# A change to a kernel

A Trainium2 kernel in Tile. Each change is traced through the code before it is run; then its result is given, and at the end why.

## The inputs

From the reference program:

~~~python
D_MODEL = 1024
BATCH = 1
SEQ = 256
DEPTH = 1
HEAD_DIM = 64
DA_HEADS = 4
DA_QK = DA_HEADS * 2 * HEAD_DIM
DA_V = DA_HEADS * 2 * HEAD_DIM
NA_HEADS = 8
NA_W = NA_HEADS * HEAD_DIM
GRID_W = 64
NA_ROWS = 8
NA_COLS = 16
Q_BLOCK = 128
D_FF = int(math.ceil(8 * D_MODEL / 3 / 256) * 256)
IN_COLS = 2 * DA_QK + DA_V + 3 * NA_W + 2 * D_MODEL
EPS = 1e-6
NEG = -1e30
MLA_HEADS = 8
MLA_NOPE_DIM = 64
MLA_ROPE_DIM = 32
MLA_QK_DIM = MLA_NOPE_DIM + MLA_ROPE_DIM
MLA_V_DIM = 64
MLA_WIDTH = MLA_HEADS * MLA_V_DIM
MLA_Q_RANK = 384
MLA_KV_RANK = 256
ROPE_THETA = 10000.0
GLA_HEADS = 4
GLA_DV = D_MODEL // 2
GLA_DK = GLA_DV // 2
GLA_HEAD_K = GLA_DK // GLA_HEADS
GLA_HEAD_V = GLA_DV // GLA_HEADS
GLA_GATE_RANK = 16
GLA_GATE_TAU = 16.0
GLA_CHUNK = 64
D_FF_2 = -(-8 * D_MODEL // (3 * 256)) * 256
NORM_EPS = 1e-6
IN_SIZES = (MLA_Q_RANK, MLA_KV_RANK, MLA_ROPE_DIM,
            GLA_DK, GLA_DK, GLA_DV, GLA_GATE_RANK, GLA_DV,
            D_MODEL, D_MODEL)
def setup_inputs(seed=0):
    out = dict(first_inputs(seed))
    for name, value in second_inputs(seed + 1).items():
        if name != "x":
            out[name + "_2"] = value
    return out
def setup_inputs(seed=0):
    import zlib
    import numpy as np
    out = dict(_drawn_inputs(seed))
    spreads = {}
    factors = {'subln_w': 3.056,
     'rpb': 2.714,
     'post_mix_w': 2.982,
     'pre_ffn_w': 3.124,
     'post_ffn_w': 4.538,
     'ln_mix_2': 6.456,
     'mla_norm_cq_2': 8.0,
     'mla_norm_ckv_2': 8.0,
     'gla_b_gate_2': 6.942,
     'gla_norm_2': 8.0,
     'ln_ffn_2': 16.566,
     'final_norm_2': 8.075}
    for name, (base, spread) in spreads.items():
        noise = np.random.default_rng([zlib.crc32(name.encode()), seed]).standard_normal(out[name].shape)
        drawn = base * np.exp(spread * noise) if base else spread * noise
        out[name] = __import__('jax').numpy.asarray(drawn.astype(out[name].dtype))
    for name, factor in factors.items():
        out[name] = (out[name] * factor).astype(out[name].dtype)
    return out
~~~

## The kernel

This version passes the check below. Parts that the changes do not touch are left out, as marked.

~~~python
from contextlib import ExitStack
import numpy as np
import concourse.bass as bass
import concourse.tile as tile
from concourse import mybir
from concourse.masks import make_identity
F32 = mybir.dt.float32
F32R = mybir.dt.float32r
BF16 = mybir.dt.bfloat16
I32 = mybir.dt.int32
U8 = mybir.dt.uint8
AF = mybir.ActivationFunctionType
ALU = mybir.AluOpType
AX = mybir.AxisListType
P = 128
D = 1024
S = 256
KD = D // P
EPS = 1e-6
NEG = -1e30
NFF = 11
P2 = 100
PR = 100
CH = 2048
LEVELS = (32, 16, 8, 4, 2, 1)
INV_FREQ = (
    1.0, 0.5623413324356079, 0.3162277638912201, 0.17782793939113617,
    0.10000000149011612, 0.05623412877321243, 0.03162277862429619, 0.017782794311642647,
    0.009999999776482582, 0.005623413249850273, 0.003162277862429619, 0.0017782794311642647,
    0.0010000000474974513, 0.000562341301701963, 0.0003162277862429619, 0.00017782794020604342,
)
def constants():
    p = np.arange(P)
    s = np.arange(S)
    dist = np.stack([-np.abs(t * P + p[:, None] - s[None, :]) for t in range(2)], axis=1)
# ... lines 36 to 45 left out
    for h in (64,) + LEVELS:
        same = (i // (2 * h)) == (j // (2 * h))
        masks.append(same & ((i // h) % 2 == 1) & ((j // h) % 2 == 0))
    masks.append(i == j)
    levels = np.stack(masks, axis=1).reshape(P, 8 * P)
    return {
# ... lines 52 to 57 left out
def body(tc, I, out, probe=None):
    nc = tc.nc
    V, A, G, T = nc.vector, nc.scalar, nc.gpsimd, nc.tensor
    ctx = ExitStack()
    with ctx:
        cst = ctx.enter_context(tc.tile_pool(name="cst", bufs=1))
        wp = ctx.enter_context(tc.tile_pool(name="wp", bufs=3))
        sb = ctx.enter_context(tc.tile_pool(name="sb", bufs=1))
        sm = ctx.enter_context(tc.tile_pool(name="sm", bufs=4))
        pp = ctx.enter_context(tc.tile_pool(name="pp", bufs=8, space=bass.MemoryType.PSUM))
        ctx.enter_context(tc.manual_schedule(engines={mybir.EngineType.PE}))
        uid = [0]
        def nm(s):
            uid[0] += 1
            return f"{s}_{uid[0]}"
        def bank():
            return pp.tile([P, 512], F32, tag="ps", name=nm("ps"))
        def acc():
            return bank(), bank()
        def small(shape, dt=F32):
            return sm.tile(list(shape), dt, tag=f"s{shape[-1]}_{len(shape)}", name=nm("s"), bufs=12 if shape[-1] == 1 else 6)
        def const(name, shape, dt=F32, bcast=False):
            t = cst.tile(list(shape), dt, tag=name, name=name)
            G.dma_start(out=t, in_=I[name].to_broadcast(list(shape)) if bcast else I[name])
            return t
        norm_w = {}
        def load_norm(name, src, eng=G):
            w = sb.tile([P, D], F32, tag="normw", name=nm("normw"), bufs=2)
            eng.dma_start(out=w, in_=src.to_broadcast([P, D]))
            norm_w[name] = w
        x = []
        for t in range(2):
            x.append(sb.tile([P, D], F32, tag="x", name=nm("x"), bufs=2))
        def load_x(t):
            for c in range(0, D, 512):
                nc.sync.dma_start(out=x[t][:, c:c + 512], in_=I["x"][0, t * P:(t + 1) * P, c:c + 512])
        load_x(0)
        load_norm("pre_mix", I["pre_mix_w"], nc.sync)
        one = cst.tile([P, 1], F32, tag="one", name="one")
        G.memset(one, 1.0)
        eps = cst.tile([P, 1], F32, tag="eps", name="eps")
        G.memset(eps, EPS)
        ident = cst.tile([P, P], F32, tag="ident", name="ident")
        make_identity(nc, ident)
        rows = cst.tile([32, P], F32, tag="rows", name="rows")
# ... lines 103 to 108 left out
        for name, r0, n in layout:
            G.dma_start(out=rows[r0:r0 + n, :], in_=I[name].rearrange("o (r p) -> (o r) p", p=P))
            col_of[name] = r0
        cols = cst.tile([P, 32], F32, tag="cols", name="cols")
        halfcols = cst.tile([P, 32], F32, tag="halfcols", name="halfcols")
        subln = cst.tile([P, 1], F32, tag="subln", name="subln")
        def col(name, k=0):
            c = col_of[name] + k
            return cols[:, c:c + 1]
        def make_cols():
            cp = bank()
            T.transpose(cp[:, :32], rows, ident[:32, :32])
            V.tensor_copy(cols, cp[:, :32])
            V.tensor_scalar(out=halfcols, in0=cols, scalar1=0.5, scalar2=None, op0=ALU.mult)
            V.tensor_scalar(out=subln, in0=col("subln_w"), scalar1=1.0 - (0.8 - 0.6), scalar2=None, op0=ALU.mult)
        dist = const("c_dist", [P, 2, S])
        colmask = const("c_colmask", [P, 64])
        lv = sb.tile([P, 4, 64], F32, tag="ropet", name="lv")
        for i, name in enumerate(("lambda_q1", "lambda_k1", "lambda_q2", "lambda_k2")):
            G.dma_start(out=lv[:, i, :], in_=I[name].to_broadcast([P, 64]))
        neglam = cst.tile([P, 1], F32, tag="neglam", name="neglam")
        def make_lambda():
            lprod = cst.tile([P, 2, 64], F32, tag="lprod", name="lprod")
            lsum = cst.tile([P, 2], F32, tag="lsum", name="lsum")
            lexp = cst.tile([P, 2], F32, tag="lexp", name="lexp")
            for i in range(2):
                tc.keep_in_program_order(
                    V.tensor_tensor(lprod[:, i, :], lv[:, 2 * i, :], lv[:, 2 * i + 1, :], op=ALU.mult))
            V.tensor_reduce(out=lsum, in_=lprod, op=ALU.add, axis=AX.X)
            tc.keep_in_program_order(A.activation(out=lexp, in_=lsum, func=AF.Exp))
            V.tensor_tensor(neglam, lexp[:, 1:2], lexp[:, 0:1], op=ALU.subtract)
            V.tensor_scalar(out=neglam, in0=neglam, scalar1=0.8 - 0.6, scalar2=None, op0=ALU.subtract)
        rpb = I["rpb_r"]
        na_bias = []
        for hd, (tag, bufs) in enumerate([("at", 3)] * 3 + [("sog", 2)] * 2 + [("gq", 1), ("gk", 1), ("bc", 1)]):
            bias = sb.tile([P, 6, 64], F32, tag=tag, name=nm("nab"), bufs=bufs)
            for s in range(2):
                src = bass.AP(tensor=rpb.tensor, offset=hd * 465 + (5 - s) * 31 + 15 - 63, ap=[[1, 64], [31, 6], [1, 64]])
                G.dma_start(out=bias[s * 64:(s + 1) * 64], in_=src)
            na_bias.append(bias)
        for bias in na_bias:
            G.tensor_tensor(out=bias, in0=bias, in1=colmask.unsqueeze(1).to_broadcast([P, 6, 64]), op=ALU.add)
        load_norm("post_mix", I["post_mix_w"])
        rope_c = cst.tile([P, 2, 32], F32, tag="rope_c", name="rope_c")
        rope_s = cst.tile([P, 2, 32], F32, tag="rope_s", name="rope_s")
        levels = cst.tile([P, 8, P], U8, tag="levels", name="levels")
        late = {}
        def load_second():
            late["causal"] = const("c_causal", [P, S])
            late["inv"] = const("c_inv", [P, 16], bcast=True)
            late["pos"] = cst.tile([P, 2], I32, tag="pos", name="pos")
            G.dma_start(out=late["pos"], in_=I["positions_2"].rearrange("o (t p) -> p (o t)", p=P))
            late["w2"] = cst.tile([16, S], F32, tag="w2", name="w2")
            G.dma_start(out=late["w2"], in_=I["gla_w_gate2_2"][0])
            late["levels"] = sb.tile([P, 8 * P], F32, tag="xn", name="levels_f", bufs=2)
            G.dma_start(out=late["levels"], in_=I["c_levels"])
        def make_second():
            tc.keep_in_program_order(V.tensor_copy(levels.rearrange("p l i -> p (l i)"), late["levels"]))
            posf = cst.tile([P, 2], F32, tag="posf", name="posf")
            tc.keep_in_program_order(V.tensor_copy(posf, late["pos"]))
            halfpi = cst.tile([P, 1], F32, tag="halfpi", name="halfpi")
            G.memset(halfpi, float(np.pi / 2))
            ang = cst.tile([P, 2, 16], F32, tag="ang", name="ang")
            turns = cst.tile([P, 2, 16], F32, tag="turns", name="turns")
            step = cst.tile([P, 2, 16], F32, tag="step", name="step")
# ... lines 174 to 176 left out
            V.tensor_scalar(out=turns, in0=turns, scalar1=12582912.0, scalar2=None, op0=ALU.add)
            V.tensor_scalar(out=turns, in0=turns, scalar1=12582912.0, scalar2=None, op0=ALU.subtract)
            rest = 2 * np.pi
            for i in range(4):
                if i < 3:
                    e = np.floor(np.log2(rest)) - 7
                    part = float(np.floor(rest / 2.0 ** e) * 2.0 ** e)
                else:
                    part = float(np.float32(rest))
                rest -= part
                V.tensor_scalar(out=step, in0=turns, scalar1=part, scalar2=None, op0=ALU.mult)
                V.tensor_tensor(ang, ang, step, op=ALU.subtract)
            pi32 = float(np.nextafter(np.float32(np.pi), np.float32(0)))
            V.tensor_scalar(out=ang, in0=ang, scalar1=pi32, scalar2=-pi32, op0=ALU.min, op1=ALU.max)
            A.activation(out=rope_s[:, :, 16:32], in_=ang, func=AF.Sin)
            V.tensor_scalar(out=rope_s[:, :, 0:16], in0=rope_s[:, :, 16:32], scalar1=-1.0, scalar2=None, op0=ALU.mult)
            A.activation(out=step, in_=ang, func=AF.Abs)
            A.activation(out=rope_c[:, :, 0:16], in_=step, func=AF.Sin, scale=-1.0, bias=halfpi)
            V.tensor_copy(rope_c[:, :, 16:32], rope_c[:, :, 0:16])
        def weights(w, r0, nk, c0, n, cut, slots=None, by=None, pin=False, apart=False):
            hi_op, lo_eng = by or (A.copy, V)
            kept = tc.keep_in_program_order if pin else lambda i: i
            raw = wp.tile([P, CH], F32, tag="raw", name=nm("raw"), bufs=3)
            rv = raw[:, :nk * n].rearrange("p (k c) -> p k c", k=nk)
            ld = nk // 2 if apart else nk
            for k in range(0, nk, ld):
                nc.sync.dma_start(out=rv[:, k:k + ld, :], in_=w[0, r0 + k * P:r0 + (k + ld) * P, c0:c0 + n].rearrange(
                    "(k p) c -> p k c", p=P))
            if slots == "misc":
                tags = (("at", 3),) * 3 + (("sog", 2),) * 2 + (("gq", 1), ("gk", 1), ("bc", 1))
                rooms = [sb.tile([P, 512], F32R, tag=tag, name=nm("wm"), bufs=bufs) for tag, bufs in tags]
                for j in range(4):
                    rp = raw[:, j * 512:(j + 1) * 512]
                    kept(hi_op(rooms[j], rp))
                    kept(lo_eng.tensor_tensor(out=rooms[4 + j], in0=rp, in1=rooms[j].bitcast(F32), op=ALU.subtract))
                return lambda e, i, c, width: rooms[4 * e + 2 * i + c // 512]
            parts = []
            step = (nk + 1) // 2 if cut == "k" else n // 2 if cut == "c" else nk
            for o in range(0, n if cut == "c" else nk, step):
                if cut == "c":
                    rp = rv[:, :, o:o + step]
                else:
                    rp = rv[:, o:min(o + step, nk), :]
                kp, np_ = rp.shape[1], rp.shape[2]
                slot = slots[len(parts)] if slots else "w"
                if slot == "w":
                    pr = [wp.tile([P, CH // 2], F32R, tag=f"w{e}", name=nm(f"w{e}"), bufs=4) for e in "hl"]
                elif slot == "qk":
                    pr = [sb.tile([P, CH // 2], F32R, tag="qk", name=nm(f"w{e}"), bufs=4) for e in "hl"]
                else:
                    both = sb.tile([P, 2, CH // 2], F32R, tag=slot, name=nm("wb"), bufs=2 if slot == "soft" else 1)
                    pr = [both[:, 0], both[:, 1]]
                pr = [q[:, :kp * np_].rearrange("p (k c) -> p k c", k=kp) for q in pr]
                kept(hi_op(pr[0], rp))
                kept(lo_eng.tensor_tensor(out=pr[1], in0=rp, in1=pr[0].bitcast(F32), op=ALU.subtract))
                parts.append(pr)
            def get(e, i, c, width):
                if cut == "c":
                    return parts[c // step][e][:, i, c % step:c % step + width]
                return parts[i // step][e][:, i % step, c:c + width]
            return get
        def split(dst, src, sl, scale=None):
            hi, lo = dst
            if scale is None:
                A.copy(sl(hi), src)
                V.tensor_tensor(sl(lo), src, sl(hi).bitcast(F32), op=ALU.subtract)
            else:
                A.activation(out=sl(hi), in_=src, func=AF.Copy, scale=scale)
                V.scalar_tensor_tensor(out=sl(lo), in0=src, scalar=scale, in1=sl(hi).bitcast(F32),
                                       op0=ALU.mult, op1=ALU.subtract)
        def pair(k, tag, bufs=1, both=False):
            if both:
                t = sb.tile([P, 2, k, S], F32R, tag=tag, name=nm(tag), bufs=bufs)
                return t[:, 0], t[:, 1]
            one_tag = bufs > 2
            return tuple(sb.tile([P, k, S], F32R, tag=tag if one_tag else tag + e, name=nm(tag), bufs=bufs) for e in "hl")
        def passes(ks):
            return [(i, k, 0, b) for i, k in ks for b in range(2)] + [(i, k, 1, 0) for i, k in ks]
        def feat(o, w, c, x, ks, first=True, last=True):
            n = 0
            for i, k, a, b in passes(ks):
                T.matmul(o, w(a, i, c, P), x[b][:, k, :],
                         start=first and n == 0, stop=last and n == 3 * len(ks) - 1)
                n += 1
        def tok(o, x, t, w, c, n, ks, first=True, last=True):
            m = 0
            for i, k, a, b in passes(ks):
                T.matmul(o, x[a][:, k, t * P:(t + 1) * P], w(b, i, c, n),
                             start=first and m == 0, stop=last and m == 3 * len(ks) - 1)
                m += 1
        kk = [(k, k) for k in range(KD)]
        def newton(sd, vm):
            r0, q, r = small([P, 1]), small([P, 1]), small([P, 1])
            V.reciprocal(r0, sd)
            V.scalar_tensor_tensor(out=q, in0=r0, scalar=r0, in1=vm, op0=ALU.mult, op1=ALU.mult)
            V.scalar_tensor_tensor(out=r, in0=q, scalar=1.5, in1=r0, op0=ALU.add, op1=ALU.mult)
            return r
        def rstd_row(src, n):
            ss, sd, vm = small([P, 1]), small([P, 1]), small([P, 1])
            scr = sb.tile([P, 512], BF16, tag="scr", name=nm("scr"), bufs=1)
            A.activation(out=scr[:, :n], in_=src, func=AF.Square, accum_out=ss)
            A.activation(out=sd, in_=ss, func=AF.Sqrt, scale=1.0 / n, bias=eps)
            V.tensor_scalar(out=vm, in0=ss, scalar1=-0.5 / n, scalar2=-0.5 * EPS, op0=ALU.mult, op1=ALU.add)
            return newton(sd, vm)
        def square_sums(ss, src, width, n):
            scr = sb.tile([P, width, n], F32, tag="scr", name=nm("scr"), bufs=1)
            A.activation(out=scr.rearrange("p h e -> p (h e)"), in_=src, func=AF.Square)
            V.tensor_reduce(out=ss, in_=scr, op=ALU.add, axis=AX.X)
        def rsqrt(ss, width, n):
# ... lines 286 to 299 left out
            return y
        def transposed(srcs, t, dst, k0, scale=None, part=P, cuts=False):
            step = 2 if cuts else len(srcs)
            for o in range(0, len(srcs), step):
                b = bank()
                n = min(step, len(srcs) - o)
                for j in range(n):
                    T.transpose(b[:part, j * P:(j + 1) * P], srcs[o + j], ident)
                split(dst, b[:part, :n * P].rearrange("p (j q) -> p j q", j=n),
                      lambda d: d[:part, k0 + o:k0 + o + n, t * P:(t + 1) * P], scale)
        def scaled_rstd(dst, src, w, n):
            sa, sc = small([P, 1]), small([P, 1])
            b0, bm, vm = small([P, 1]), small([P, 1]), small([P, 1])
            sd = small([P, 1])
            for a, acc_ in zip(src, (sa, sc)):
                scr = sb.tile([P, 512], BF16, tag="scr", name=nm("scr"), bufs=1)
                A.activation(out=scr, in_=a, func=AF.Square, accum_out=acc_)
            V.tensor_tensor(dst[0], src[0], w[0], op=ALU.mult)
            V.tensor_scalar(out=b0, in0=sa, scalar1=1.0 / n, scalar2=EPS, op0=ALU.mult, op1=ALU.add)
            V.tensor_scalar(out=bm, in0=sa, scalar1=-0.5 / n, scalar2=-0.5 * EPS, op0=ALU.mult, op1=ALU.add)
            V.tensor_tensor(dst[1], src[1], w[1], op=ALU.mult)
            A.activation(out=sd, in_=sc, func=AF.Sqrt, scale=1.0 / n, bias=b0)
            V.scalar_tensor_tensor(out=vm, in0=sc, scalar=-0.5 / n, in1=bm, op0=ALU.mult, op1=ALU.add)
            return newton(sd, vm)
        def halves(a):
            return [a[:, 0:512], a[:, 512:1024]]
        def norm_to(xt, w, t, dst):
            xn = sb.tile([P, D], F32, tag="xn", name=nm("xn"), bufs=2)
            r = scaled_rstd(halves(xn), halves(xt), halves(w), D)
            for g, a in enumerate(halves(xn)):
                V.tensor_scalar(out=a, in0=a, scalar1=r, scalar2=None, op0=ALU.mult)
                transposed([a[:, j * P:(j + 1) * P] for j in range(4)], t, dst, 4 * g, cuts=g == 0)
        def first_norm(xt, w, t, dst):
            sa, sc, b0, sd, ss, vm = (small([P, 1]) for _ in range(6))
            for a, acc_ in zip(halves(xt), (sa, sc)):
                scr = sb.tile([P, 512], BF16, tag="scr", name=nm("scr"), bufs=1)
                A.activation(out=scr, in_=a, func=AF.Square, accum_out=acc_)
            V.tensor_scalar(out=b0, in0=sa, scalar1=1.0 / D, scalar2=EPS, op0=ALU.mult, op1=ALU.add)
            A.activation(out=sd, in_=sc, func=AF.Sqrt, scale=1.0 / D, bias=b0)
            V.tensor_scalar(out=vm, in0=sc, scalar1=1.0 / D, scalar2=b0, op0=ALU.mult, op1=ALU.add)
            V.tensor_scalar(out=vm, in0=vm, scalar1=-0.5, scalar2=None, op0=ALU.mult)
            r = newton(sd, vm)
            xn = sb.tile([P, D], F32, tag="xn", name=nm("xn"), bufs=2)
            for g, (a, b, c) in enumerate(zip(halves(xn), halves(xt), halves(w))):
                V.scalar_tensor_tensor(out=a, in0=b, scalar=r, in1=c, op0=ALU.mult, op1=ALU.mult)
                transposed([a[:, j * P:(j + 1) * P] for j in range(4)], t, dst, 4 * g, cuts=g == 0)
        def add_normed(o, w, xt):
            on = sb.tile([P, D], F32, tag="xn", name=nm("xn"), bufs=2)
            r = scaled_rstd(halves(on), o, halves(w), D)
            for a, b in zip(halves(on), halves(xt)):
                V.scalar_tensor_tensor(out=b, in0=a, scalar=r, in1=b, op0=ALU.mult, op1=ALU.add)
            return xt
        def add_plain(o, xt):
            for g, b in enumerate(halves(xt)):
                V.tensor_tensor(b, o[g], b, op=ALU.add)
            return xt
        root = cst.tile([P, 1], F32, tag="root", name="root")
        def ready_root(after):
            A.activation(out=root, in_=after, func=AF.Square)
            A.activation(out=root, in_=root, func=AF.Sqrt)
        def down(accs, x, w, first, last, tiles=(0, 1)):
            for t in tiles:
                for h in range(2):
                    tok(accs[t][h], x, t, w, h * 512, 512, [(0, 0), (1, 1)], first, last)
        DOWN_SLOTS = (("gate0", "gate1"), ("soft", "soft"), ("qk", "qk"))
        def finish(accs, pend):
            n = len(pend) - 1
            order = [(0, h, i) for i in range(n + 1) for h in range(2)] + [(1, 0, 0), (1, 1, 0)]
            order += [(1, h, i) for h in range(2) for i in range(1, n + 1)]
            for t, h, i in order:
                a, d = pend[i]
                tok(accs[t][h], a, t, d, h * 512, 512, [(0, 0), (1, 1)], False, i == n)
        BY = ((A.copy, V), (A.copy, G))
        BX = ((A.copy, V), (V.tensor_copy, G))
        def start_weights(w, c0, n):
            return [weights(w, 512 * q, 4, c0, n, "k", by=BX[q], pin=True) for q in range(2)]
        def next_weights(w, c0, n):
            return [weights(w, 512 * q, 4, c0, n, "k", (s, s), by=BY[q], pin=True)
                    for q, s in enumerate(("qk", "soft"))]
        def ffn(prep, wg, wu, wd, hooks={}):
            h = pair(KD, "h")
            accs = []
            ah = sb.tile([P, 4, S], F32R, tag="va", name=nm("ah"))
            al = sb.tile([P, 4, S], F32R, tag="vb", name=nm("al"))
            g = start_weights(wg, 0, 512)
            def down_weights(i):
                return weights(wd, i * S, 2, 0, D, "k", "misc" if i == NFF - 1 else DOWN_SLOTS[i % 3], pin=i < 2)
            sils, gu = [], []
            for t in range(2):
                prep(t, h)
                if not t:
                    u = next_weights(wu, 0, 512)
                gu.append((bank(), bank()))
                for o, w in zip(gu[t], (g, u)):
                    for q in range(2):
                        tok(o, h, t, w[q], 0, 512, [(i, 4 * q + i) for i in range(4)], q == 0, q == 1)
            for gb, ub in gu:
                sil = sb.tile([P, 512], F32, tag="sil", name=nm("sil"), bufs=3)
                tc.keep_in_program_order(A.activation(out=sil, in_=gb, func=AF.Silu))
                V.tensor_tensor(sil, sil, ub, op=ALU.mult)
                sils.append(sil)
            pend = [((ah[:, 2 * i:2 * i + 2], al[:, 2 * i:2 * i + 2]), i) for i in range(2)]
            for i in range(2, NFF):
                if i in hooks:
                    hooks[i]()
                g = weights(wg, 0, KD, i * S, S, "c")
                u = weights(wu, 0, KD, i * S, S, "c")
                gb, ub = bank(), bank()
                for o, w in ((gb, g), (ub, u)):
                    for c in range(2):
                        feat(o[:, c * S:(c + 1) * S], w, c * P, h, kk)
                    if i == 2 and o is gb:
                        for t in range(2):
                            transposed([sils[t][:, j * P:(j + 1) * P] for j in range(4)], t, (ah, al), 0)
                if i < NFF - 2:
                    if not accs:
                        accs = [acc(), acc()]
                    for a, j in pend:
                        down(accs, a, down_weights(j), first=j == 0, last=False)
                    pend = []
                sil = sb.tile([P, 512], F32, tag="sil", name=nm("sil"), bufs=3)
                with tc.high_priority(offset=P2):
                    A.activation(out=sil, in_=gb, func=AF.Silu)
                    V.tensor_tensor(sil, sil, ub, op=ALU.mult)
                if i == NFF - 3:
                    a = (sb.tile([P, 2, S], F32R, tag="va", name=nm("ah")), sb.tile([P, 2, S], F32R, tag="vb", name=nm("al")))
                else:
                    a = pair(2, "act", bufs=2)
                with tc.high_priority(offset=P2):
                    split(a, sil.rearrange("p (k q) -> p k q", k=2), lambda d: d)
                pend.append((a, i))
            ready_root(a[0].bitcast(F32)[:, 0, 0:1])
            finish(accs, [(a, down_weights(j)) for a, j in pend])
            return accs
        pool_of_work = []
        def fill(n):
            while n and pool_of_work:
                try:
                    next(pool_of_work[0])
                    n -= 1
                except StopIteration:
                    pool_of_work.pop(0)
        def proj_feat(w, c0, n, x, evac):
            ahead = weights(w, 0, KD, c0, S, "c")
            for c in range(c0, c0 + n, S):
                wt = ahead
                if c + S < c0 + n:
                    ahead = weights(w, 0, KD, c + S, S, "c")
                b = bank()
                for j in range(2):
                    feat(b[:, j * S:(j + 1) * S], wt, j * P, x, kk)
                    if j == 1:
                        evac((c - c0) // P, b)
                    yield
        def proj_tok(w, c0, n, x, accs, half):
            for g in range(2):
                wt = weights(w, 4 * P * g, 4, c0, n, "k")
                for t in range(2):
                    tok(accs[t][half][:, :n], x, t, wt, 0, n, [(i, 4 * g + i) for i in range(4)],
                        first=g == 0, last=g == 1)
                    yield
        def run(gen):
            for _ in gen:
                pass
        A.activation(out=root, in_=one, func=AF.Sqrt)
        w_in = I["w_in"]
        h = pair(KD, "h")
        accv = [[bank(), None], [bank(), None]]
        wv = [weights(w_in, 0, 4, 1024, 512, "k", apart=True)]
        load_x(1)
        wv.append(weights(w_in, 512, 4, 1024, 512, "k", apart=True))
        for t in range(2):
            first_norm(x[t], norm_w["pre_mix"], t, h)
            for q in range(2):
                tok(accv[t][0], h, t, wv[q], 0, 512, [(i, 4 * q + i) for i in range(4)], q == 0, q == 1)
        if probe:
            probe("h", h[0].bitcast(F32)); probe("h_l", h[1].bitcast(F32))
        qk = {}
        for name in ("qa", "ka", "qb", "kb"):
            qk[name] = sb.tile([P, 4, S], F32, tag="qk", name=name, bufs=4)
        slopes = [2.0 ** (-2.0 * (i + 1)) for i in range(4)]
        def evac_qa(c, b):
            for j in range(2):
                V.tensor_scalar(out=qk["qa"][:, c + j, :], in0=b[:, j * S:(j + 1) * S],
                                scalar1=0.125 / slopes[c + j], scalar2=None, op0=ALU.mult)
        def evac_to(name, scale):
            def f(c, b):
                V.tensor_scalar(out=qk[name][:, c:c + 2, :], in0=b.rearrange("p (k q) -> p k q", k=2),
                                scalar1=scale, scalar2=None, op0=ALU.mult)
            return f
        run(proj_feat(w_in, 0, 512, h, evac_qa))
        make_cols()
        run(proj_feat(w_in, 512, 512, h, evac_to("ka", 1.0)))
        for t in range(2):
            accv[t][1] = bank()
        run(proj_tok(w_in, 2560, 512, h, accv, 1))
        va = sb.tile([P, 2, 512], F32, tag="va", name="va")
        vb = sb.tile([P, 2, 512], F32, tag="vb", name="vb")
        for t in range(2):
            A.copy(va[:, t, :], accv[t][0])
        make_lambda()
        slope_t = cst.tile([P, 4, 2], F32, tag="slope_t", name="slope_t")
# ... lines 502 to 504 left out
        def diff_scores(t):
            e = sb.tile([P, 4, 2, S], F32, tag="soft", name=nm("soft"), bufs=2)
            m = small([P, 4, 2])
            for hp in range(2):
                for c in range(2):
                    b = bank()
                    for j in range(2):
                        T.matmul(b[:, j * S:(j + 1) * S], qk["qa"][c * 64:(c + 1) * 64, 2 * hp + j, t * P:(t + 1) * P],
                                 qk["ka"][c * 64:(c + 1) * 64, 2 * hp + j, :], start=True, stop=True)
                    for j in range(2):
                        hd = 2 * hp + j
# ... lines 516 to 521 left out
            for hd in range(4):
                for c in range(2):
                    A.activation(out=e[:, hd, c, :], in_=e[:, hd, c, :], func=AF.Exp, scale=slopes[hd],
                                 bias=nm_[:, hd, c:c + 1], accum_out=l[:, hd, c:c + 1])
            rl = small([P, 4, 2])
# ... lines 527 to 534 left out
        def blocks(srcs):
            b = bank()
            for j, s in enumerate(srcs):
                T.transpose(b[:, j * P:(j + 1) * P], s, ident)
            pt = sb.tile([P, 512], F32, tag="pt", name=nm("pt"), bufs=3)
            A.copy(pt, b)
            return pt
        def diff_values(t):
# ... lines 543 to 552 left out
            on = sb.tile([P, 4, P], F32, tag="on", name=nm("on"), bufs=2)
# ... lines 554 to 561 left out
        def near_scores(heads):
            if not eb:
                for _ in range(2):
                    eb.append(sb.tile([P, 8, S], F32, tag="soft", name=nm("soft"), bufs=2))
# ... lines 566 to 579 left out
        def exps(e, m, scale):
            nm_ = small([P, 8])
            V.tensor_scalar(out=nm_, in0=m, scalar1=-scale, scalar2=None, op0=ALU.mult)
            l = small([P, 8])
            for hd in range(8):
                A.activation(out=e[:, hd, :], in_=e[:, hd, :], func=AF.Exp, scale=scale,
                             bias=nm_[:, hd:hd + 1], accum_out=l[:, hd:hd + 1])
            r = small([P, 8])
            V.reciprocal(r, l)
            return r
        def values(e, r, nkt, v):
# ... lines 591 to 593 left out
            def step(hg):
                pts[hg] = blocks([e[:, (4 * hg + j) // nkt, (4 * hg + j) % nkt * P:((4 * hg + j) % nkt + 1) * P]
                                  for j in range(4)])
            def use(hg):
                for j in range(4):
                    hd, kt = (4 * hg + j) // nkt, (4 * hg + j) % nkt
                    T.matmul(o[:, hd * 64:(hd + 1) * 64], pts[hg][:, j * P:(j + 1) * P],
                             v(kt, hd), start=kt == 0, stop=kt == nkt - 1)
# ... lines 602 to 610 left out
            on = sb.tile([P, 4, P], F32, tag="on", name=nm("on"), bufs=2)
# ... lines 612 to 614 left out
        def spread(on, t, y, scale=None):
            transposed([on[:, j, :] for j in range(4)], t, y, 0, scale)
        gates = [sb.tile([P, KD, S], F32, tag=f"gate{i}", name=f"gate{i}") for i in range(2)]
        def evac_gate(i, bias, gates):
            k0 = col_of["b_gate"] + i * KD
            def f(c, b):
                if bias:
                    for j in range(2):
                        A.activation(out=gates[i][:, c + j, :], in_=b[:, j * S:(j + 1) * S], func=AF.Tanh,
                                     scale=0.5, bias=halfcols[:, k0 + c + j:k0 + c + j + 1])
                else:
                    A.activation(out=gates[i][:, c:c + 2, :], in_=b.rearrange("p (k q) -> p k q", k=2),
                                 func=AF.Tanh, scale=0.5)
            return f
# ... lines 629 to 665 left out
        def merge(wa, wb, wo, xa, xb, gates):
# ... lines 667 to 670 left out
            for cc in range(2):
                a, bw = ahead
                for pr in range(2):
# ... lines 674 to 676 left out
                    for i, (o, w, y) in enumerate(((ab, a, xa), (bb, bw, xb))):
# ... lines 678 to 681 left out
                        mi = sb.tile([P, 512], F32, tag="sil", name=nm("mg"), bufs=3)
# ... lines 683 to 686 left out
                    mp = pair(2, "act", bufs=2) if k < 6 else (
                        sb.tile([P, 2, S], F32R, tag="va", name=nm("ah")), sb.tile([P, 2, S], F32R, tag="vb", name=nm("al")))
# ... lines 689 to 702 left out
        def after_mix(t, h):
            with tc.high_priority(offset=PR):
                add_normed(accs[t], norm_w["post_mix"], x[t])
                norm_to(x[t], norm_w["pre_ffn"], t, h)
            if probe:
                probe(f"x1_{t}", x[t])
# ... lines 709 to 711 left out
        w_in = I["w_in_2"]
# ... lines 713 to 729 left out
        kr = cst.tile([P, 2, 32], F32, tag="kr", name="kr")
        krt = cst.tile([P, 2, 32], F32, tag="krt", name="krt")
        def rope(dst, tmp, src, t, heads):
            ct = rope_c[:, t, :].unsqueeze(1).to_broadcast([P, heads, 32])
            s1 = rope_s[:, t, 0:16].unsqueeze(1).to_broadcast([P, heads, 16])
            s2 = rope_s[:, t, 16:32].unsqueeze(1).to_broadcast([P, heads, 16])
            V.tensor_tensor(tmp, src, ct, op=ALU.mult)
            V.tensor_tensor(dst[:, :, 0:16], src[:, :, 16:32], s1, op=ALU.mult)
            V.tensor_tensor(dst[:, :, 16:32], src[:, :, 0:16], s2, op=ALU.mult)
            V.tensor_tensor(dst, dst, tmp, op=ALU.add)
        gq = sb.tile([P, 2, S], F32, tag="gq", name="gq")
        gk = sb.tile([P, 2, S], F32, tag="gk", name="gk")
        def evac_g(dst, scale):
            def f(c, b):
                V.tensor_scalar(out=dst.rearrange("p k q -> p (k q)"), in0=b, scalar1=scale, scalar2=None, op0=ALU.mult)
            return f
        gates = [sb.tile([P, KD, S], F32, tag=f"gate{i}", name=f"gate2{i}") for i in range(2)]
# ... lines 747 to 750 left out
        def low_rank(t):
            cs = sb.tile([P, D], F32, tag="xn", name=nm("xn"), bufs=2)
            r = rstd_row(accc[t][0][:, :384], 384)
            V.tensor_scalar(out=cs[:, :384], in0=accc[t][0][:, :384], scalar1=r, scalar2=None, op0=ALU.mult)
            r = rstd_row(accc[t][1][:, :256], 256)
            V.tensor_scalar(out=cs[:, 384:640], in0=accc[t][1][:, :256], scalar1=r, scalar2=None, op0=ALU.mult)
            return cs
        def low_rank_T(t, cs):
            for dst, name, n, c0 in ((cqT, "mla_norm_cq_2", 3, 0), (ckvT, "mla_norm_ckv_2", 2, 384)):
                b = bank()
                for k in range(n):
                    T.transpose(b[:, k * P:(k + 1) * P], cs[:, c0 + k * P:c0 + (k + 1) * P], ident)
                for k in range(n):
                    split(dst, b[:, k * P:(k + 1) * P], lambda d: d[:, k, t * P:(t + 1) * P], col(name, k))
# ... lines 765 to 773 left out
        qc = sb.tile([P, 2, 8, 96], F32, tag="soft", name="qc", bufs=2)
        kc = sb.tile([P, 2, 8, 96], F32, tag="soft", name="kc", bufs=2)
        vc = sb.tile([P, 2, 8, 64], F32, tag="va", name="vc")
        for g in range(2):
            wt = weights(I["mla_w_uq_2"], 0, 3, g * 384, 384, "k")
            for t in range(2):
# ... lines 780 to 783 left out
                tmp = sb.tile([P, 4, 32], F32, tag="ropet", name=nm("ropet"))
# ... lines 785 to 787 left out
        for t in range(2):
            for g in range(2):
                tok(acck[t][g], ckvT, t, wt, g * 512, 512, [(k, k) for k in range(2)])
            for g in range(2):
                src = acck[t][g].rearrange("p (h d) -> p h d", h=4)
                A.copy(kc[:, t, 4 * g:4 * g + 4, 0:64], src[:, :, 0:64])
                V.tensor_copy(vc[:, t, 4 * g:4 * g + 4, :], src[:, :, 64:128])
            G.tensor_copy(kc[:, t, :, 64:96], kr[:, t:t + 1, :].to_broadcast([P, 8, 32]))
        accg = [acc(), acc()]
        run(proj_tok(w_in, 1696, 264, h, accg, 0))
        glr = cst.tile([P, 2, 16], F32, tag="glr", name="glr")
        for t in range(2):
            V.tensor_copy(glr[:, t, :], accg[t][0][:, 0:16])
        run(proj_tok(w_in, 1960, 264, h, accg, 1))
        sog = [sb.tile([P, 512], F32, tag="sog", name=nm("sog"), bufs=2) for _ in range(2)]
        for t in range(2):
            for a, b in ((sog[t][:, 0:248], accg[t][0][:, 16:264]), (sog[t][:, 248:512], accg[t][1][:, 0:264])):
                A.activation(out=a, in_=b, func=AF.Tanh, scale=0.5)
                V.scalar_tensor_tensor(out=a, in0=a, scalar=1.0, in1=b, op0=ALU.add, op1=ALU.mult)
        qT = [sb.tile([P, 4, S], F32, tag="qk", name=nm("qT"), bufs=4) for _ in range(2)]
        kT = [sb.tile([P, 4, S], F32, tag="qk", name=nm("kT"), bufs=4) for _ in range(2)]
        def heads_T(t):
            for src, dst in ((qc[:, t], qT), (kc[:, t], kT)):
                for g in range(2):
                    b = bank()
                    for j in range(4):
                        T.transpose(b[:96, j * P:(j + 1) * P], src[:, 4 * g + j, :], ident)
                    (A.copy if g else V.tensor_copy)(dst[g][:96, :, t * P:(t + 1) * P],
                                                     b[:96, :].rearrange("p (j q) -> p j q", j=4))
        heads_T(0)
        b = bank()
        for t in range(2):
            T.transpose(b[:16, t * P:(t + 1) * P], glr[:, t, :], ident)
        glrT = cst.tile([16, S], F32, tag="glrT", name="glrT")
        V.tensor_copy(glrT, b[:16, :S])
        heads_T(1)
        zb = bank()
        for j in range(2):
            T.matmul(zb[:, j * S:(j + 1) * S], late["w2"][:, j * P:(j + 1) * P], glrT, start=True, stop=True)
        za = sb.tile([P, 2, S], F32, tag="sil", name="za", bufs=3)
        zn = sb.tile([P, 2, S], F32, tag="sil", name="zn", bufs=3)
        for j in range(2):
            V.tensor_scalar(out=zn[:, j, :], in0=zb[:, j * S:(j + 1) * S], scalar1=col("gla_b_gate_2", j),
                            scalar2=0.0, op0=ALU.add, op1=ALU.min)
            A.activation(out=za[:, j, :], in_=zb[:, j * S:(j + 1) * S], func=AF.Abs, bias=col("gla_b_gate_2", j))
        A.activation(out=za, in_=za, func=AF.Exp, scale=-1.0)
        A.activation(out=za, in_=za, func=AF.Ln, bias=one)
        V.tensor_tensor(zn, zn, za, op=ALU.subtract)
        bc = sb.tile([P, 2, S], F32, tag="bc", name="bc")
        scanm = sb.tile([P, 8, 64], F32, tag="sil", name="scanm", bufs=3)
        G.memset(scanm, 1.0)
        G.memset(scanm[:, :, 0:1], 0.0)
        V.tensor_tensor_scan(out=bc.rearrange("p k q -> p (k q)"), data0=scanm.rearrange("p c e -> p (c e)"),
                             data1=zn.rearrange("p k q -> p (k q)"), initial=0.0, op0=ALU.mult, op1=ALU.add)
        if probe:
            probe("bc", bc)
        proj_g = [[bank()], [bank()]]
        run(proj_tok(w_in, 1184, 512, h, proj_g, 0))
        vg = sb.tile([P, 2, 512], F32, tag="vb", name="vg")
        for t in range(2):
            A.copy(vg[:, t, :], proj_g[t][0])
        em, rm = [], []
        scale = 96.0 ** -0.5
        def latent_scores(t):
            nk = (t + 1) * P
            e = sb.tile([P, 8, nk], F32, tag="soft", name=nm("soft"), bufs=2)
            m = small([P, 8])
            for hp in range(4):
                b = bank()
                for j in range(2):
                    hd = 2 * hp + j
                    T.matmul(b[:, j * nk:(j + 1) * nk], qT[hd // 4][:96, hd % 4, t * P:(t + 1) * P],
                             kT[hd // 4][:96, hd % 4, :nk], start=True, stop=True)
                for j in range(2):
                    hd = 2 * hp + j
                    V.tensor_tensor_reduce(out=e[:, hd, :], in0=b[:, j * nk:(j + 1) * nk],
                                           in1=late["causal"][:, S - nk:], scale=1.0, scalar=-3e38,
                                           op0=ALU.add, op1=ALU.max, accum_out=m[:, hd:hd + 1])
            em.append(e)
            rm.append(exps(e, m, scale))
        ITAU = 1.0 / 16.0
        shp = "p k q -> p (k q)"
        at = [sb.tile([P, 4, P], F32, tag="at", name=nm("at"), bufs=3) for _ in range(2)]
# ... lines 871 to 873 left out
        last = sb.tile([P, 2, 4, 64], F32, tag="lastd", name="lastd")
        def fac():
            return sb.tile([P, 2, S], F32, tag="sil", name=nm("fac"), bufs=3)
        def mix_tile():
            return sb.tile([P, 2, S], F32, tag="acth", name=nm("mt"), bufs=2)
        def gram(left, right, pr):
            b = bank()
            ps = slice(pr * 64, (pr + 1) * 64)
            for tt in range(2):
                for hp in range(2):
                    tq = slice(tt * P, (tt + 1) * P)
                    T.matmul(b[:, (2 * tt + hp) * P:(2 * tt + hp + 1) * P], left[ps, hp, tq], right[ps, hp, tq],
                             start=True, stop=True)
            return b.rearrange("p (h i) -> p h i", h=4)
        def factors(H):
            m, f = mix_tile(), fac()
            fv, bb, qv, kv, mv = [a.rearrange(shp).rearrange("p (n s e) -> p n s e", s=2, e=H) for a in (f, bc, gq, gk, m)]
            if H == 64:
                lv_ = last.rearrange("p k (n s) e -> p (k n) s e", s=2)
                A.activation(out=fv[:, :, 0, :], in_=lv_[:, :, 0, :], func=AF.Exp, scale=ITAU)
                A.activation(out=fv[:, :, 1, :], in_=bb[:, :, 1, :], func=AF.Exp, scale=ITAU)
            else:
                ref = bb[:, :, 0, H - 1:H].to_broadcast([P, 512 // (2 * H), H])
                G.tensor_tensor(out=fv[:, :, 0, :], in0=ref, in1=bb[:, :, 0, :], op=ALU.subtract)
                G.tensor_tensor(out=fv[:, :, 1, :], in0=bb[:, :, 1, :], in1=ref, op=ALU.subtract)
                A.activation(out=f, in_=f, func=AF.Exp, scale=ITAU)
            G.tensor_tensor(out=mv[:, :, 0, :], in0=kv[:, :, 0, :], in1=fv[:, :, 0, :], op=ALU.mult)
            G.tensor_tensor(out=mv[:, :, 1, :], in0=qv[:, :, 1, :], in1=fv[:, :, 1, :], op=ALU.mult)
            return m
        def level(H, m):
            for pr in range(2):
                bw = gram(m, m, pr) if H else gram(gk, gq, pr)
                li = (64,) + LEVELS + (0,)
                V.copy_predicated(at[pr], levels[:, li.index(H), :].unsqueeze(1).to_broadcast([P, 4, P]), bw)
        def across():
            f = fac()
            fv = f.rearrange("p k (c e) -> p k c e", e=64)
            G.tensor_tensor(out=fv[:, :, 0, :], in0=last[:, :, 0, :], in1=bv[:, :, 1, 63:64].to_broadcast([P, 2, 64]), op=ALU.add)
            G.tensor_copy(fv[:, :, 1, :], last[:, :, 1, :])
            G.tensor_copy(fv[:, :, 2, :], bv[:, :, 2, :])
            G.tensor_tensor(out=fv[:, :, 3, :], in0=bv[:, :, 3, :], in1=bv[:, :, 2, 63:64].to_broadcast([P, 2, 64]), op=ALU.add)
            A.activation(out=f, in_=f, func=AF.Exp, scale=ITAU)
            m = mix_tile()
            G.tensor_tensor(out=m[:, :, 0:P], in0=gk[:, :, 0:P], in1=f[:, :, 0:P], op=ALU.mult)
            G.tensor_tensor(out=m[:, :, P:S], in0=gq[:, :, P:S], in1=f[:, :, P:S], op=ALU.mult)
            return m
        def across_scores(m):
            ao = sb.tile([P, 4, P], F32, tag="at", name=nm("at"), bufs=3)
            for pr in range(2):
                b = bank()
                ps = slice(pr * 64, (pr + 1) * 64)
                for hp in range(2):
                    T.matmul(b[:, hp * P:(hp + 1) * P], m[ps, hp, 0:P], m[ps, hp, P:S], start=True, stop=True)
                A.copy(ao[:, 2 * pr:2 * pr + 2, :], b[:, :S].rearrange("p (h i) -> p h i", h=2))
            return ao
# ... lines 929 to 961 left out
        for t in range(2):
# ... lines 963 to 969 left out
            on = sb.tile([P, 4, P], F32, tag="on", name=nm("on"), bufs=2)
# ... lines 971 to 987 left out
        def after_mix_2(t, h):
            with tc.high_priority(offset=PR):
                add_plain(accs3[t], x[t])
                norm_to(x[t], norm_w["ln_ffn"], t, h)
            if probe:
                probe(f"x3_{t}", x[t])
        accs4 = ffn(after_mix_2, I["ffn_w_gate_2"], I["ffn_w_up_2"], I["ffn_w_down_2"])
        for t in range(2):
            add_plain(accs4[t], x[t])
            y = sb.tile([P, D], F32, tag="xn", name=nm("xn"), bufs=2)
# ... lines 998 to 1001 left out
_OUTS = [((1, 256, 1024), "float32")]
# ... lines 1003 to 1015 left out
def kernel(**inputs):
# ... lines 1017 to 1020 left out
    for name, a in arrays_of(inputs).items():
        arrays[f"in_{name}_dram"] = a
        aps[name] = nc.dram_tensor(f"in_{name}_dram", a.shape, mybir.dt.from_np(a.dtype), kind="ExternalInput").ap()
    shape, dtype = _OUTS[0]
    out = nc.dram_tensor("out_0_dram", shape, mybir.dt.from_np(np.dtype(dtype)), kind="ExternalOutput").ap()
# ... lines 1026 to 1030 left out
~~~

## The check

Each version is built for the chip and then run in the instruction-level simulator with its race detector on. The run must end, and the outputs must be finite and agree with the reference within bounds. A version can fail by a data race, a semaphore race, a deadlock, NaN or inf, wrong values, a read of memory that it has not written, or a refusal by the build. The simulator fills memory that was never written with NaN and refuses most reads of bytes that still belong to an earlier tile. Tile gives a tile its slot at its first write; tiles of one tag take their slots in the order in which the code first writes them, while other ready work may be reordered; a deadlock over slots is found when the kernel is built. The race detector takes semaphore waits and drains, with what follows from them, as order. Queue order serves between TensorE's matmuls and transposes, except in the row-tile case below; on another engine it does not order a compute instruction's write after an earlier compute instruction's read, whatever the distance. It also counts as data races, when nothing orders them, two engines on one PSUM bank and 32-partition quadrant, reads included; two matmuls from different row tiles of one tiling mode into one bank and quadrant; and two Pool instructions in which different Q7 cores both read or both write the same 16 partitions, the cores being counted from each operand's start partition. A wait on an engine's compute instruction covers its earlier compute instructions. Most reads of SBUF or PSUM bytes last written under another tensor's name are refused, padding included.

## Change 1, to the kernel above

~~~diff
--- before.py
+++ after.py
@@ -20,6 +20,8 @@
 NEG = -1e30
 NFF = 11
 P2 = 100
+WARM = 50
+ORD = 1
 PR = 100
 CH = 2048
 LEVELS = (32, 16, 8, 4, 2, 1)
@@ -193,12 +195,12 @@
             A.activation(out=step, in_=ang, func=AF.Abs)
             A.activation(out=rope_c[:, :, 0:16], in_=step, func=AF.Sin, scale=-1.0, bias=halfpi)
             V.tensor_copy(rope_c[:, :, 16:32], rope_c[:, :, 0:16])
-        def weights(w, r0, nk, c0, n, cut, slots=None, by=None, pin=False, apart=False):
+        def weights(w, r0, nk, c0, n, cut, slots=None, by=None, pin=False, later=None):
             hi_op, lo_eng = by or (A.copy, V)
             kept = tc.keep_in_program_order if pin else lambda i: i
             raw = wp.tile([P, CH], F32, tag="raw", name=nm("raw"), bufs=3)
             rv = raw[:, :nk * n].rearrange("p (k c) -> p k c", k=nk)
-            ld = nk // 2 if apart else nk
+            ld = nk // 2 if later is not None else nk
             for k in range(0, nk, ld):
                 nc.sync.dma_start(out=rv[:, k:k + ld, :], in_=w[0, r0 + k * P:r0 + (k + ld) * P, c0:c0 + n].rearrange(
                     "(k p) c -> p k c", p=P))
@@ -227,8 +229,13 @@
                     both = sb.tile([P, 2, CH // 2], F32R, tag=slot, name=nm("wb"), bufs=2 if slot == "soft" else 1)
                     pr = [both[:, 0], both[:, 1]]
                 pr = [q[:, :kp * np_].rearrange("p (k c) -> p k c", k=kp) for q in pr]
-                kept(hi_op(pr[0], rp))
-                kept(lo_eng.tensor_tensor(out=pr[1], in0=rp, in1=pr[0].bitcast(F32), op=ALU.subtract))
+                def parted(pr=pr, rp=rp):
+                    kept(hi_op(pr[0], rp))
+                    kept(lo_eng.tensor_tensor(out=pr[1], in0=rp, in1=pr[0].bitcast(F32), op=ALU.subtract))
+                if later is None:
+                    parted()
+                else:
+                    later.append(parted)
                 parts.append(pr)
             def get(e, i, c, width):
                 if cut == "c":
@@ -329,7 +336,7 @@
             for g, a in enumerate(halves(xn)):
                 V.tensor_scalar(out=a, in0=a, scalar1=r, scalar2=None, op0=ALU.mult)
                 transposed([a[:, j * P:(j + 1) * P] for j in range(4)], t, dst, 4 * g, cuts=g == 0)
-        def first_norm(xt, w, t, dst):
+        def first_norm(xt, w):
             sa, sc, b0, sd, ss, vm = (small([P, 1]) for _ in range(6))
             for a, acc_ in zip(halves(xt), (sa, sc)):
                 scr = sb.tile([P, 512], BF16, tag="scr", name=nm("scr"), bufs=1)
@@ -340,9 +347,9 @@
             V.tensor_scalar(out=vm, in0=vm, scalar1=-0.5, scalar2=None, op0=ALU.mult)
             r = newton(sd, vm)
             xn = sb.tile([P, D], F32, tag="xn", name=nm("xn"), bufs=2)
-            for g, (a, b, c) in enumerate(zip(halves(xn), halves(xt), halves(w))):
+            for a, b, c in zip(halves(xn), halves(xt), halves(w)):
                 V.scalar_tensor_tensor(out=a, in0=b, scalar=r, in1=c, op0=ALU.mult, op1=ALU.mult)
-                transposed([a[:, j * P:(j + 1) * P] for j in range(4)], t, dst, 4 * g, cuts=g == 0)
+            return xn
         def add_normed(o, w, xt):
             on = sb.tile([P, D], F32, tag="xn", name=nm("xn"), bufs=2)
             r = scaled_rstd(halves(on), o, halves(w), D)
@@ -461,17 +468,35 @@
         def run(gen):
             for _ in gen:
                 pass
-        A.activation(out=root, in_=one, func=AF.Sqrt)
         w_in = I["w_in"]
         h = pair(KD, "h")
+        warm = bank()
+        for _ in range(WARM):
+            T.transpose(warm[:, :P], ident, ident)
         accv = [[bank(), None], [bank(), None]]
-        wv = [weights(w_in, 0, 4, 1024, 512, "k", apart=True)]
-        load_x(1)
-        wv.append(weights(w_in, 512, 4, 1024, 512, "k", apart=True))
-        for t in range(2):
-            first_norm(x[t], norm_w["pre_mix"], t, h)
-            for q in range(2):
-                tok(accv[t][0], h, t, wv[q], 0, 512, [(i, 4 * q + i) for i in range(4)], q == 0, q == 1)
+        with tc.manual_schedule(engines={mybir.EngineType.Activation, mybir.EngineType.DVE}):
+            A.activation(out=root, in_=one, func=AF.Sqrt)
+            splits = []
+            wv = [weights(w_in, 0, 4, 1024, 512, "k", later=splits)]
+            load_x(1)
+            wv.append(weights(w_in, 512, 4, 1024, 512, "k", later=splits))
+            for t in range(2):
+                xn = first_norm(x[t], norm_w["pre_mix"])
+                if not t:
+                    splits.pop(0)()
+                for g in range(2):
+                    transposed([xn[:, (4 * g + j) * P:(4 * g + j + 1) * P] for j in range(4)], t, h, 4 * g, cuts=g == 0)
+                if not t:
+                    splits.pop(0)()
+                for q in range(2):
+                    tok(accv[t][0], h, t, wv[q], 0, 512, [(i, 4 * q + i) for i in range(4)], q == 0, q == 1)
+                if not t and ORD:
+                    for f in splits:
+                        f()
+                    splits = []
+            if splits:
+                    for f in splits:
+                        f()
         if probe:
             probe("h", h[0].bitcast(F32)); probe("h_l", h[1].bitcast(F32))
         qk = {}
~~~

### Trace

1. The hunks, in the diff's order.
   - Constants: `WARM = 50`, `ORD = 1`.
   - `weights` signature: `apart=False` becomes `later=None`, and `ld = nk // 2 if later is not None else nk`. This touches tag "raw" and the two load DMAs.
   - `weights` body: the two splitting instructions move into `parted`, run at once when `later` is None, otherwise appended to the list. Tags "wh" and "wl", `bufs=4` each.
   - `first_norm(xt, w)`: loses `t, dst`, no longer transposes, returns `xn` (tag "xn", 2 slots).
   - Opening: a `warm` bank (tag "ps") with 50 transposes; the Sqrt on `root`, the loads, the norm, the splits and the matmuls move under a `manual_schedule` for Activation and DVE; deferred splits are called at chosen points.

2. Constants and signature. `nk` is 4 in both opening calls, so `ld` is 2 and each call issues two DMAs of `rv[:, 0:2, :]` and `rv[:, 2:4, :]`, 1024 columns each. With `splits = []` passed, `later is not None` is true although the list is empty, so the halves are kept. The only printed callers of `apart` are the two replaced lines. Closed.

3. Closure binding in `parted`. Question: do all deferred calls split the last part? `def parted(pr=pr, rp=rp)` binds both per part. `kept`, `hi_op` and `lo_eng` are per call of `weights`, with `by` None giving `A.copy` and `V`. Closed by the default arguments.

4. Number of deferred splits. With `cut == "k"`, `step = (4 + 1) // 2 = 2`, and `for o in range(0, 4, 2)` gives two parts. The first call appends S0 and S1 (rows 0 to 511); the second appends S2 and S3 (rows 512 to 1023). The list is [S0, S1, S2, S3]. Each owns one "wh" and one "wl" tile, so all four slots of each tag are used, with no reuse within the opening.

5. The warm-up. `warm = bank()` takes one of eight banks; the 50 `T.transpose(warm[:, :P], ident, ident)` write the same [128,128] fp32 area. `ident` is written by `make_identity(nc, ident)` earlier, under that name. All are PE writes to one bank from one full-size row tile, so queue order serves. Nobody reads `warm`. Banks live: warm, two of `accv`, and the transposing ones, within eight. Closed.

6. `first_norm`. Does the caller rebuild the old slices? For g = 1, j = 3 the slice is `xn[:, 896:1024]`, and the old form gave `a[:, 384:512]` of the second half, the same columns. `transposed` gets `t, h, 4 * g, cuts=g == 0`, as before. Both halves of `xn` are written by `scalar_tensor_tensor` before return. Two "xn" slots cover t = 0 and t = 1. Closed.

7. The opening loop by hand, t = 0. `xn = first_norm(...)`; then `splits.pop(0)()` runs S0. Two calls of `transposed` fill `h[:, 0:8, 0:128]`. Then `splits.pop(0)()` runs S1. The list is now [S2, S3]. So `wv[0]` is fully written: its `parts[0]` and `parts[1]`.

8. Next in t = 0: `for q in range(2): tok(accv[t][0], h, t, wv[q], 0, 512, ...)`.
   - q = 0 reads `wv[0]`: `parts[i // 2][e][:, i % 2, 0:512]` for i = 0 to 3, written by S0 and S1. Good.
   - q = 1 reads `wv[1]`. Its first matmul is i = 0, e = 0, so `parts[0][0]`, the "wh" tile of S2.
   Question: who has written it? The only writer is `hi_op(pr[0], rp)` inside `parted`, and S2 is still in the list.

9. The remaining calls are in `if not t and ORD:` with `for f in splits: f()`, which stands after the `for q` loop. So S2 and S3 are traced after the twelve q = 1 matmuls of t = 0. Could Tile move the writes in front? Dependencies are recorded per instruction as it is traced, from earlier accesses; a write traced later becomes a write after read and is held behind those matmuls. PE also follows program order under the outer `manual_schedule`. Scheduling therefore cannot put S2 first. The `raw` DMA having landed does not help either, since the matmuls read the split tiles, not `raw`.

10. What the bytes hold. S2 and S3 are the third and fourth users of "wh" and "wl", with `bufs=4`, at the start of the kernel. No printed earlier write to these tiles exists, so at those reads the tiles have neither a write nor, since a slot comes with the first write, a settled slot. If the read goes through, it meets never-written memory. A build that stops on a slotless tile would be another form of the same fault.

11. t = 1, for completeness. `splits` is `[]`, so no pop happens (`if not t`). `first_norm(x[1], ...)` and the transposes run; q = 0 and q = 1 read written tiles, since S2 and S3 are now traced. The closing `if splits:` is skipped. Only t = 0 is wrong: `accv[0][0]` contracts half its rows with unwritten weights.

12. The Activation and DVE order. Question: does the fixed order close a cycle by itself? ACT runs Sqrt on `root`, the squares of `x[0]`, the Sqrt into `sd`, S0's copy, the evacuations, S1's copy. The squares and the two copies need DMAs on sync already issued, the Sqrt into `sd` also needs `b0` from DVE, which DVE computes from the first square's sum, and the evacuations need PE transposes that precede the matmuls. `scr` with one slot is reused on ACT alone. DVE's work follows the same sequence. `one`, read by the Sqrt, is memset earlier. S2's ACT copy waits for matmuls that do not wait for it, apart from the missing slot of step 10. No separate deadlock shows.

13. Weighing. The fault of steps 8 and 9 is certain on every schedule, and is the first trouble met: the q = 1 matmuls at t = 0 read `wv[1]`'s split tiles before any write. The forecast is a refused read of unwritten memory, with a build stop over a slotless tile as the less likely form. The riskiest other accesses, the warm bank and the returned `xn`, closed.

Verdict before the run: it reads memory that it has not written, or goes out of bounds (chance of passing: 3 in 100).

### Result

The version read memory that it had not written, or went out of bounds.

~~~text
RuntimeError: Attempt to read data for sbuf tensor wh_24_216 (id: 41) accessed memory that's uninitialized
~~~

## Trying a fix

Steps 8 to 10 found this fault. The tile `wh_24_216` carries the tag "wh" of the split high parts, likely the one that S2 should have filled, read by the `q == 1` matmuls at `t == 0` while S2 and S3 stay in `splits`.

~~~diff
--- before.py
+++ after.py
@@ -22,5 +22,4 @@
 P2 = 100
 WARM = 50
-ORD = 1
 PR = 100
 CH = 2048
@@ -490,12 +489,8 @@
                     splits.pop(0)()
                 for q in range(2):
+                    if q and not t:
+                        while splits:
+                            splits.pop(0)()
                     tok(accv[t][0], h, t, wv[q], 0, 512, [(i, 4 * q + i) for i in range(4)], q == 0, q == 1)
-                if not t and ORD:
-                    for f in splits:
-                        f()
-                    splits = []
-            if splits:
-                    for f in splits:
-                        f()
         if probe:
             probe("h", h[0].bitcast(F32)); probe("h_l", h[1].bitcast(F32))
~~~

S2 and S3 are now traced after the first twelve matmuls and before the twelve that read them, so those reads wait for the writes. Four parts still fill exactly four slots of "wh" and "wl", and their "raw" tile waits on nothing from PE. The late settings of `ORD` had the same fault and are gone. The remaining risk is a deadlock or race from the fixed Activation and DVE order against left-out lines, which looks small. Chance of passing: 88 in 100.

The patched version passed the check.

The pass confirms that running S2 and S3 between the two `tok` calls at t = 0 cures the fault, and that the fixed Activation and DVE order brings no deadlock or race; the patched version was not run on a chip. The warm-up and the deferral stay. Given up are the `ORD` switch and the place of the last two splits behind all of the first tile's matmuls. The `ORD` hunk was not tested alone.

## Why change 1 failed

The rule comes from the check and from how Tile records accesses: SBUF that was never written may not be read as a matmul's operand, and a write traced after a read is ordered behind it, so no schedule could have mended this. Before the change `weights` traced its splits before it returned, so every part was written ahead of any `tok`.

On a chip (not run) those matmuls would take stale SBUF bytes as half of the contraction for tokens 0 to 127, so the harm is real.

The trace in hindsight. The forecast was right, and steps 8 and 9 decided it. The count holds: `passes` over four pairs gives 8 + 4 = 12 matmuls for q = 1.

The result settles the doubt in step 10: the build did not stop on the tile, and the read was refused. Counting the calls of `nm` in the printed code up to that point gives the name `wh_24` to the high part of S2, so the message names the tile of step 8. Step 12 found no separate deadlock. The failing version was built, so no deadlock over slots was found in it, but its run shows nothing past the refused read. The patched version ran to the end with the warm-up, the returned `xn` and the fixed Activation and DVE order in place, which bears out steps 5, 6 and 12 for its own order of splits.

To carry over. When a change defers a tile's writes into closures, list each closure's call site and check that it precedes, in the traced program, the first read of that tile; Tile does not move a later-traced write ahead of an earlier-traced read.
